# A change to a kernel

A Trainium2 kernel in Tile. Each change is traced through the code before it is run; then its result is given, and at the end why.

## The inputs

From the reference program:

~~~python
D_MODEL = 1024
BATCH = 1
SEQ = 256
DEPTH = 2
GRID_W = 64
CTX_LEN = 256
EPS = 1e-6
N_MOD = 6
F_GROUPS = 4
F_GROUP_DIM = 64
F_WIDTH = F_GROUPS * F_GROUP_DIM
NA_HEADS = 8
NA_HEAD_DIM = 64
NA_WIDTH = NA_HEADS * NA_HEAD_DIM
WIN_H = 8
WIN_W = 16
Q_BLOCK = 16
KEY_SPAN = Q_BLOCK + WIN_W
CONV_GROUPS = 4
CONV_GROUP_DIM = 64
CONV_WIDTH = CONV_GROUPS * CONV_GROUP_DIM
CONV_K = 3
N_BRANCH = 3
Q_OFF = F_WIDTH
K_OFF = Q_OFF + NA_WIDTH
V_OFF = K_OFF + NA_WIDTH
U_OFF = V_OFF + NA_WIDTH
B_OFF = U_OFF + CONV_WIDTH
C_OFF = B_OFF + CONV_WIDTH
G_OFF = C_OFF + CONV_WIDTH
PROJ_WIDTH = G_OFF + N_BRANCH * D_MODEL
SPLITS = (Q_OFF, K_OFF, V_OFF, U_OFF, B_OFF, C_OFF, G_OFF)
D_FF = 2816
N_EXPERTS = 8
TOP_K = 2
D_FF_EXPERT = 3584
N_DENSE = (DEPTH + 1) // 2
N_MOE = DEPTH // 2
kernel_name = "hybrid_fnet_natten_shortconv_moe_dit"
_drawn_inputs = setup_inputs
def setup_inputs(seed: int = 0) -> dict:
    key = jax.random.key(seed)
    ks = jax.random.split(key, 24)
    f32 = jnp.float32
    D = D_MODEL
    def nrm(k, shape, scale):
        return jax.random.normal(k, shape, f32) * scale
    return {
        "x": nrm(ks[0], (BATCH, SEQ, D), 1.0),
        "c": nrm(ks[1], (BATCH, D), 1.0),
        "ctx": nrm(ks[2], (BATCH, CTX_LEN, D), 1.0),
        "c_ctx": nrm(ks[3], (D,), 1.0),
        "norm1_g": 1.0 + nrm(ks[4], (DEPTH, D), 0.1),
        "norm2_g": 1.0 + nrm(ks[5], (DEPTH, D), 0.1),
        "w_ada": nrm(ks[6], (DEPTH, D, N_MOD * D), 0.5 * D ** -0.5),
        "b_ada": nrm(ks[7], (DEPTH, N_MOD * D), 0.01),
        "w_in": nrm(ks[8], (DEPTH, D, PROJ_WIDTH), D ** -0.5),
        "conv_w": nrm(ks[9], (DEPTH, CONV_K, CONV_WIDTH), CONV_K ** -0.5),
        "na_rpb": nrm(ks[10], (DEPTH, NA_HEADS, 2 * WIN_H - 1, 2 * WIN_W - 1), 0.1),
        "w_fourier": nrm(ks[11], (DEPTH, F_WIDTH, D), F_WIDTH ** -0.5),
        "w_na": nrm(ks[12], (DEPTH, NA_WIDTH, D), NA_WIDTH ** -0.5),
        "w_conv_out": nrm(ks[13], (DEPTH, CONV_WIDTH, D), CONV_WIDTH ** -0.5),
        "w_out": nrm(ks[14], (DEPTH, D, D), D ** -0.5),
        "ffn_w_gate": nrm(ks[15], (N_DENSE, D, D_FF), D ** -0.5),
        "ffn_w_up": nrm(ks[16], (N_DENSE, D, D_FF), D ** -0.5),
        "ffn_w_down": nrm(ks[17], (N_DENSE, D_FF, D), D_FF ** -0.5),
        "moe_router": nrm(ks[18], (N_MOE, D, N_EXPERTS), D ** -0.5),
        "moe_w_gate": nrm(ks[19], (N_MOE, N_EXPERTS, D, D_FF_EXPERT), D ** -0.5),
        "moe_w_up": nrm(ks[20], (N_MOE, N_EXPERTS, D, D_FF_EXPERT), D ** -0.5),
        "moe_w_down": nrm(ks[21], (N_MOE, N_EXPERTS, D_FF_EXPERT, D), D_FF_EXPERT ** -0.5),
        "final_g": 1.0 + nrm(ks[22], (D,), 0.1),
    }
def setup_inputs(seed=0):
    import zlib
    import numpy as np
    out = dict(_drawn_inputs(seed))
    spreads = {}
    factors = {}
    for name, (base, spread) in spreads.items():
        noise = np.random.default_rng([zlib.crc32(name.encode()), seed]).standard_normal(out[name].shape)
        drawn = base * np.exp(spread * noise) if base else spread * noise
        out[name] = jnp.asarray(drawn.astype(out[name].dtype))
    for name, factor in factors.items():
        out[name] = (out[name] * factor).astype(out[name].dtype)
    return out
~~~

## The kernel

This version passes the check below. Parts that the changes do not touch are left out, as marked.

~~~python
from contextlib import ExitStack
import numpy as np
import concourse.bass as bass
import concourse.tile as tile
from concourse import mybir
F32 = mybir.dt.float32
F32R = mybir.dt.float32r
I32 = mybir.dt.int32
U32 = mybir.dt.uint32
AF = mybir.ActivationFunctionType
ALU = mybir.AluOpType
AX = mybir.AxisListType
PE, ACT, DVE = mybir.EngineType.PE, mybir.EngineType.Activation, mybir.EngineType.DVE
TAIL = (PE, ACT)
CHAIN = {PE, DVE}
P = 128
D = 1024
KD = 8
S = 256
T = 512
L = 2
GW = 64
EPS = 1e-6
FF = 22
FF_GROUPS = ((0, 8), (8, 8), (16, 6))
NE = 8
FE = 7
NEG = -1e30
RING = 12
SCRATCH = 2048
HALVES = 5
SIDE = (0, 2, 2, 2, 2, 2, 3, 3)
SPLITS = (6, 9, 11, 13, 14, 14, 16, 16)
LAG = ((), (), (0, 1), (2,), (3, 4), (5,), (6,), (7,))
START = (("a0", 0), ("a0", 1), ("v", 0), ("a0", 2), ("a0", 3), ("qk", 2), ("a0", 4), ("a0", 5), ("v", 1), ("a0", 6), ("a0", 7), ("qk", 3))
DENSE = (("q1 k1", "f0", "f1", "A0 A1", "q2", "k2", "u0", "u1", "q3", "k3", "B0 B1", "c0", "c1", "b0", "b1", "", ""),
         ("f0", "f1 u0", "u1 q2", "k2", "A0 q3", "k3", "B0 c0", "c1 b0", "b1"))
EARLY = (("cc", (KD, 2)), ("sel2", (2,)), ("g1", (L, KD)), ("bada", (L, 48)), ("ident", (P,)))
LATER = (("g2", (L, KD)), ("gf", (KD,)), ("convw", (L, 2, 3)), ("tri", (P,)), ("iot", (P,)),
         ("router", (KD, 32)), ("sel8", (NE,)))
FOURIER = (("cd", (S,)), ("cl", (2, S)), ("nsl", (2, S)))
class Stream:
    def __init__(self, net, plan, ahead, parts, aside=0):
        self.aside = aside
        self.net, self.plan, self.ahead, self.parts = net, plan, ahead, parts
        self.units = [(i, j) for i, (_, _, nu, _, _) in enumerate(plan) for j in range(nu)]
        self.loaded, self.raws, self.halves = 0, {}, 0
        self.at, self.made, self.count, self.ready = 0, 0, 0, {}
        self.alive, self.kept, self.used = [], {}, []
        self.hold = len(self.units)
    def load(self, upto):
        nc = self.net.nc
        while self.loaded < min(upto, len(self.plan)):
            _, src, _, n, pool = self.plan[self.loaded]
            if pool is None:
                if self.halves == HALVES:
                    return
                self.halves += 1
            eng = nc.gpsimd if self.loaded < self.aside else nc.sync
            if pool is None:
                t = self.net.halves()
                for j in range(2):
                    eng.dma_start(t[j], src[:, j * D:(j + 1) * D])
            else:
                t = pool.tile([P, 2048], F32, tag="raw", name="raw")
# ... lines 66 to 68 left out
    def upto(self, n=None):
        self.hold = len(self.units) if n is None else n
        self.make()
    def make(self):
        net = self.net
        while self.made < self.hold:
            i, j = self.units[self.made]
            key, _, nu, n, _ = self.plan[i]
            whole = key[0] in ("a0", "at")
            if not whole and len(self.alive) == len(self.parts) or self.made > self.at + 8:
                return
            self.load(i + self.ahead)
            if i not in self.raws:
                return
            raw = self.raws[i]
            if whole:
                self.ready[self.made] = raw
            else:
                m = n // nu
                wh, wl = self.parts[self.count % len(self.parts)]
                h = wh.tile([P, 1024], F32R, tag="wh", name="wh")
                lo = wl.tile([P, 1024], F32R, tag="wl", name="wl")
                net.split(h[:, :m], lo[:, :m], raw[:, j * m:(j + 1) * m])
                self.ready[self.made] = (h, lo)
                self.alive.append(self.made)
                self.count += 1
            if j == nu - 1:
                del self.raws[i]
            self.made += 1
    def next(self, *key, keep=False):
        i, _ = self.units[self.at]
        assert self.plan[i][0] == key, (self.plan[i][0], key)
        self.free()
        u = self.ready.pop(self.at)
        self.halves -= self.plan[i][4] is None
        if keep:
            self.kept[id(u)] = self.at
        else:
            self.used = [self.at]
        self.at += 1
        return u
    def free(self, *units):
        for x in self.used + [self.kept.pop(id(u)) for u in units]:
            if x in self.alive:
                self.alive.remove(x)
        self.used = []
        self.make()
class Net:
    def __init__(self, nc, tc, es, a):
        self.nc, self.tc, self.a = nc, tc, a
        pool = lambda name, bufs=1, **kw: es.enter_context(tc.tile_pool(name=name, bufs=bufs, **kw))
        self.cst = pool("cst")
        self.wraw = pool("wraw", 3)
        self.wh = pool("wh", 4)
        self.wl = pool("wl", 4)
        self.ps = pool("ps", 8, space=bass.MemoryType.PSUM)
        self.tmp = pool("tmp", 2)
    def bank(self):
        return self.ps.tile([P, 512], F32, tag="ps", name="ps")
    def t2(self, dt=F32):
        return self.tmp.tile([P, T], dt, tag="t2", name="t2", bufs=5)
    def act(self, out, x, func, **kw):
        self.last = self.nc.scalar.activation(out, x, func, **kw).ins
    def after_last(self, inst):
        self.tc.add_manual_dep(inst.ins, self.last.name,
                               mybir.DependencyInfo(mybir.DependencyClass.NoSync, mybir.DependencyReason.DATA),
                               reason="table")
    def table(self, func):
        self.after_last(self.nc.scalar.preload_act_table(func))
    def split(self, h, lo, src):
        self.nc.scalar.copy(h, src)
        self.nc.vector.tensor_sub(lo, src, h.bitcast(F32))
    def mm3(self, ps, wh, wl, xh, xl, start, stop):
        nc = self.nc
        nc.tensor.matmul(ps, wh, xh, start=start, stop=False)
        nc.tensor.matmul(ps, wh, xl, start=False, stop=False)
        nc.tensor.matmul(ps, wl, xh, start=False, stop=stop)
    def unit_mm(self, todo, x, n0, n1, k0=0, nk=KD, ks=None):
        xh, xl = x
        for k in range(nk) if ks is None else ks:
            c = slice((k0 + k) * P, (k0 + k + 1) * P)
            for ps, (h, lo) in todo:
                self.mm3(ps[:, n0:n1], h[:, c], lo[:, c], xh(k)[:, n0:n1], xl(k)[:, n0:n1], k == 0, k == nk - 1)
def pairs(pool, n, name, dt, w=T, bufs=None):
    ts = [pool.tile([P, 2, w], dt, tag=f"w{w}", name=f"{name}{i}", bufs=bufs) for i in range((n + 1) // 2)]
    return lambda k: ts[k // 2][:, k % 2]
def side(l):
    if l == 0:
        blocks = iter(range(16, 48, 2))
        return [[(next(blocks), 2) for _ in range(n)] for n in SIDE]
    return [[(2 * i, 2 if i < 8 else 1)] for i in range(24)]
def make_plan(a, net):
    plan = []
    add = lambda key, src, nu=2, n=2048: plan.append((key, src, nu, n, None if key[0] == "a0" else net.wraw))
    def mixing(l, side):
        w = a["w_in"][l]
        if l == 0:
            for n, i in START:
                if n == "a0":
                    add((n, i), a["w_a0"][i], 1)
                else:
                    add((n, l), w[i])
        else:
            for n, i in (("qk", 2), ("qk", 3), ("v", 0), ("v", 1)):
                add((n, l), w[i])
        order = (("f", 6), ("qk", 4), ("u", 7), ("qk", 5), ("c", 9), ("b", 8))
        for i in (0, 1, 2, 3, 4, 5) if l == 0 else (0, 2, 1, 3, 4, 5):
            n, j = order[i]
            add((n, l), w[j])
        for m in range(KD):
            add(("gb", l), a["w_gb"][l, 2 * m])
            add(("gb", l), a["w_gb"][l, 2 * m + 1])
            for b, _ in side[m] if side else ():
                add(("at", l, b), a["w_at"][l, b // 2], 1)
        for g in range(4):
            add(("out", l), a["w_out"][l, g])
    mixing(0, side(0))
    side1 = side(1)
    for f0, nf in FF_GROUPS:
        for f in range(f0, f0 + nf):
            add(("gu",), a["w_gu"][f])
            for m, _ in side1[f]:
                add(("at", 1, m), a["w_at"][1, m // 2], 1)
        for g in range(4):
            n = 2 * nf * P
            add(("dn",), a["w_dn"][g, :, f0 * P * 2:f0 * P * 2 + n], 2, n)
            if f0 + nf == FF:
                for m, _ in side1[FF + g] if g < 2 else ():
                    add(("at", 1, m), a["w_at"][1, m // 2], 1)
    mixing(1, [])
    return plan
def expert_plan(a, pools):
    plan, n = [], 0
    steps = [(e, f) for e in range(NE) for f in range(FE)]
    for i in range(len(steps) + 1):
        srcs = []
        if i < len(steps):
            e, f = steps[i]
            srcs += [(("g", e, f), a["moe_g"][e, f, hf]) for hf in range(2)]
            srcs += [(("u", e, f), a["moe_u"][e, f, hf]) for hf in range(2)]
        if i > 0:
            e, f = steps[i - 1]
            srcs += [(("d", e, f), a["moe_d"][e, f, hf]) for hf in range(2)]
        for key, src in srcs:
            plan.append((key, src, 2, 2048, pools[n % len(pools)]))
            n += 1
    return plan
def build(nc, tc, a, out):
    with ExitStack() as es:
        net = Net(nc, tc, es, a)
        cst, tmp = net.cst, net.tmp
        st = Stream(net, make_plan(a, net), 3, [(net.wh, net.wl)] * 4)
        def packed(name, parts, pool, eng):
            sizes = [int(np.prod(sh)) for _, sh in parts]
            t = pool.tile([P, sum(sizes)], F32, name=name)
            eng.dma_start(t, a[name])
            views, o = [], 0
            for (_, sh), n in zip(parts, sizes):
# ... lines 227 to 229 left out
                if len(sh) == 3:
                    v = v.rearrange("p (a b c) -> p a b c", a=sh[0], b=sh[1])
                views.append(v)
                o += n
            return views
        cc, sel2, g1, bada, ident = packed("early", EARLY, cst, nc.scalar)
        first = ExitStack()
        ctx = first.enter_context(tc.tile_pool(name="ctx", bufs=1, reuse_waits="tile"))
        res = [p.tile([P, KD, S], F32, name=f"res{s}") for s, p in enumerate((cst, ctx))]
        def load_x(s):
            for k in range(0, KD, 4):
                nc.sync.dma_start(res[s][:, k:k + 4], a["xT"][:, s, k:k + 4])
        ones = cst.tile([P, P], F32, name="ones")
        nc.vector.memset(ones, 1.0)
        eps = cst.tile([P, 1], F32, name="eps")
        nc.vector.memset(eps, EPS)
        cs = ctx.tile([P, KD, 32], F32, name="cs")
        nc.vector.memset(cs, 0.0)
        net.act(cs[:, :, 0:2], cc, AF.Silu)
        net.table(AF.Sqrt)
        mods = [cst.tile([P, 48, 2], F32, name=f"mod{l}") for l in range(L)]
        sc0 = cst.tile([P, KD, 2], F32, name="sc0")
        def mod_first(k):
            w = st.next("a0", k)
            pm = net.bank()
            for kk in range(KD):
                q = kk % 4
                nc.tensor.matmul(pm[32 * q:32 * q + 32, :S], cs[:, kk, :], w[kk // 4][:, q * S:(q + 1) * S],
                                 start=kk < 4, stop=kk >= 4)
            row = net.t2()
            nc.scalar.copy(row[:, :S], pm[:, :S])
            return pm, row
        def mod_first_end(k, pm, row):
            pt = pm[:, S:S + 4].rearrange("p (a b) -> p a b", a=2)
            for j in range(2):
                nc.tensor.matmul(pt[:, j], row[:, j * P:(j + 1) * P], sel2, start=True, stop=True)
            nc.vector.tensor_tensor(mods[0][:, k:k + KD + 1:KD], pt,
                                    bada[:, 0, k:k + KD + 1:KD, None].to_broadcast([P, 2, 2]), op=ALU.add)
            nc.vector.scalar_tensor_tensor(sc0[:, k], mods[0][:, KD + k], 1.0,
                                           g1[:, 0, k:k + 1].to_broadcast([P, 2]), op0=ALU.add, op1=ALU.mult)
        def mod_blocks(l, m, ns, csb, junk):
            w = st.next("at", l, m)
            for j in range(2):
                for s in range(ns):
                    nc.vector.tensor_tensor_reduce(junk, w[:, j * D:(j + 1) * D], csb[s], 1.0,
                                                   bada[:, l, m + j:m + j + 1], ALU.mult, ALU.add,
                                                   mods[l][:, m + j, s:s + 1])
        def scales(l, which, g, ns=2):
            t = cst.tile([P, KD, 2], F32, name=f"sc{l}{which}")
            nc.vector.scalar_tensor_tensor(
                t[:, :, :ns], mods[l][:, (3 * which + 1) * KD:(3 * which + 2) * KD, :ns], 1.0,
                g[:, l, :, None].to_broadcast([P, KD, ns]), op0=ALU.add, op1=ALU.mult)
            return t
        acc = cst.tile([P, T], F32, name="acc")
        LAT, CTX, ALL = (0, S), (S, T), (0, T)
        lastsq = {}
        def square(k, cols):
            c = slice(*cols)
            sq = net.t2() if k else acc
            for c0 in range(cols[0], cols[1], S):
                nc.scalar.activation(sq[:, c0:c0 + S], res[c0 // S][:, k], AF.Square)
                lastsq[c0, c0 + S] = sq
            if 0 < k < KD - 1:
                nc.vector.tensor_add(acc[:, c], acc[:, c], sq[:, c])
        def rms(cols):
            pm = net.bank()
            n = (cols[1] - cols[0]) // P
            for t in range(n):
                c0 = cols[0] + t * P
                for x in (acc, lastsq[c0 // S * S, c0 // S * S + S]):
                    nc.tensor.matmul(pm[:, t:t + 1], x[:, c0:c0 + P], ones[:, 0:1], start=x is acc, stop=x is not acc)
            return root(pm[:, 0:n])
        def root(sums):
            rt = tmp.tile([P, 4], F32, tag="rt", name="rt", bufs=2)[:, :sums.shape[-1]]
            net.act(rt, sums, AF.Sqrt, bias=eps, scale=1.0 / D)
            nc.vector.reciprocal(rt, rt)
            return rt
        def spread(rt):
            n = rt.shape[-1]
            pm = net.bank()
            for t in range(n):
                nc.tensor.matmul(pm[:, t * P:(t + 1) * P], rt[:, t:t + 1].to_broadcast([P, P]), ident,
                                 start=True, stop=True)
            return pm[:, :n * P]
        R = {}
        def rstd(cols):
            R[cols[0]] = spread(rms(cols))
        def norm_chunk(l, which, sc, hx, k, *parts):
            t = net.t2()
            todo = [(cols[0] // S, slice(*cols), *(x(k)[:, cols[0]:cols[1]] for x in hx),
                     mods[l][:, 3 * which * KD + k, cols[0] // S:cols[0] // S + 1]) for cols in parts]
            with tc.high_priority() if k < 3 and LAT in parts else ExitStack():
                for s, c, _, _, _ in todo:
                    nc.vector.scalar_tensor_tensor(t[:, c], res[s][:, k], sc[:, k, s:s + 1], R[s * S],
                                                   op0=ALU.mult, op1=ALU.mult)
                for _, c, hh, _, sh in todo:
                    net.act(hh, t[:, c], AF.Identity, bias=sh)
                for _, c, hh, hl, sh in todo:
                    nc.vector.scalar_tensor_tensor(hl, t[:, c], sh, hh.bitcast(F32), op0=ALU.add, op1=ALU.subtract)
        def gated_add(l, which, m, pm, cols):
            for s in range(cols[0] // S, cols[1] // S):
                c = slice(s * S, s * S + S)
                nc.vector.scalar_tensor_tensor(
                    res[s][:, m], pm[:, c], mods[l][:, (3 * which + 2) * KD + m, s:s + 1], res[s][:, m],
                    op0=ALU.mult, op1=ALU.add)
        def project_out(l, which, unit, x, nk, m, cols, last, between=None):
            pm = net.bank()
            half = nk // 2
            net.unit_mm([(pm, unit)], x, cols[0], cols[1], 0, nk, range(half))
            if between:
                between()
            net.unit_mm([(pm, unit)], x, cols[0], cols[1], 0, nk, range(half, nk))
            gated_add(l, which, m, pm, cols)
            if last:
                square(m, cols)
        def into_norm(l, which, key, x, nk, m0):
            us = [st.next(*key, keep=True) for _ in range(2)]
            for j in range(2):
                project_out(l, which, us[j], x, nk, m0 + j, LAT, True)
            project_out(l, which, us[0], x, nk, m0, CTX, True)
            st.free(us[0])
            with tc.high_priority():
                rt = rms(LAT)
            def between():
                with tc.high_priority():
                    R[0] = spread(rt)
            project_out(l, which, us[1], x, nk, m0 + 1, CTX, True, between)
            st.free(us[1])
        later = []
        def mixing(act, den, to_gates, gate, own, l, wide, beside=None):
            last = l == L - 1
            nq = S if last else T
            streams = (0,) if last else (0, 1)
            hx = pairs(to_gates, KD, "hh", F32R), pairs(to_gates, KD, "hl", F32R)
            v = pairs(act, 4, "v", F32, T, wide)
            def project(unit, n):
                pm = net.bank()
                net.unit_mm([(pm, unit)], hx, 0, n)
                return pm
            def values(pv, unit, kk, i, ts=range(4)):
                (h, lo), k, c = unit, 2 * kk + i, slice(i * 512, i * 512 + 512)
                for t in ts:
                    r = slice(t * P, t * P + P)
                    net.mm3(pv[t], hx[0](k)[:, r], hx[1](k)[:, r], h[:, c], lo[:, c], k == 0, k == KD - 1)
            qs, ks = {}, {}
            def queries(c, pm):
                for j in range(2):
                    q = qs[2 * c + j] = den.tile([P, 2, nq], F32R, tag="q", name="q", bufs=4)
                    own, other = (slice(64 * x, 64 * x + 64) for x in (j, 1 - j))
                    near = c < 1 + l
                    for o in (own, other)[:1 + near]:
                        nc.scalar.mul(q[o, 0], pm[own, :nq], 0.125)
                    for o in (own, other)[:1 + near]:
                        nc.vector.scalar_tensor_tensor(q[o, 1], pm[own, :nq], 0.125, q[own, 0].bitcast(F32),
                                                       op0=ALU.mult, op1=ALU.subtract)
                    if not near:
                        nc.gpsimd.dma_start(q[other], q[own])
            def keys(c, pm):
                for j in range(2):
                    k = ks[2 * c + j] = den.tile([P, T], F32R, tag="k", name="k", bufs=4)
                    own, other = (slice(64 * x, 64 * x + 64) for x in (j, 1 - j))
                    nc.scalar.copy(k[own], pm[own])
                    nc.vector.tensor_sub(k[other], pm[own], k[own].bitcast(F32))
            def job_q(c):
                queries(c, project(st.next("qk", l), nq))
            def job_k(c):
                keys(c, project(st.next("qk", l), T))
            def job_f(c):
                nc.scalar.copy(zf[:, c, :nq], project(st.next("f", l), nq)[:, :nq])
            def job_u(c):
                nc.scalar.copy(zu[:, c, :nq], project(st.next("u", l), nq)[:, :nq])
            def job_c(c):
                pm = project(st.next("c", l), nq)
                u, x, w = zu[:, c], cx[:, c], later[2][:, l, c]
                nc.vector.tensor_mul(u[:, :nq], u[:, :nq], pm[:, :nq])
                nc.scalar.mul(x[:, :nq], u[:, :nq], w[:, 1:2])
                for s in streams:
                    b = s * S
                    nc.vector.scalar_tensor_tensor(x[:, b + 1:b + S], u[:, b:b + S - 1], w[:, 0:1],
                                                   x[:, b + 1:b + S], op0=ALU.mult, op1=ALU.add)
                    nc.vector.scalar_tensor_tensor(x[:, b:b + S - 1], u[:, b + 1:b + S], w[:, 2:3],
                                                   x[:, b:b + S - 1], op0=ALU.mult, op1=ALU.add)
            def job_b(c):
                pm = project(st.next("b", l), nq)
                x = cx[:, c, :nq]
                nc.vector.tensor_mul(x, x, pm[:, :nq])
                net.split(ych(c)[:, :nq], ycl(c)[:, :nq], x)
            gates = []
            def job_gate():
                pm = project(st.next("gb", l), nq)
                g = gate.tile([P, nq], F32, tag="g", name="g", bufs=3)
                net.act(g, pm[:, :nq], AF.Sigmoid)
                gates.append(g)
            abs_ = {}
            four = []
            def fourier_a(s):
                cd = four[0]
                ab = abs_[s] = act.tile([P, 2, 512], F32, tag="w512", name="ab", bufs=wide)
                for t in range(2):
                    pm = net.bank()
                    for c in range(2):
                        nc.tensor.matmul(pm[:, c * S:(c + 1) * S], zf[:, c, s * S + t * P:s * S + t * P + P],
                                         cd, start=True, stop=True)
                    nc.scalar.copy(ab[:, t], pm)
            def fourier_b(s):
                ab, (_, cl, nsl) = abs_[s], four
                pm = net.bank()
                for c in range(2):
                    for t in range(2):
                        nc.tensor.matmul(pm[:, c * S:(c + 1) * S], ab[:, t, c * S:c * S + P], cl[:, t],
                                         start=t == 0, stop=False)
                        nc.tensor.matmul(pm[:, c * S:(c + 1) * S], ab[:, t, c * S + P:c * S + 2 * P], nsl[:, t],
                                         start=False, stop=t == 1)
                for c in range(2):
                    net.split(yfh(c)[:, s * S:s * S + S], yfl(c)[:, s * S:s * S + S], pm[:, c * S:(c + 1) * S])
            prob, pts = {}, {}
            def scores(c, s, j):
                nk = T if s == 0 else S
                k0 = T - nk
                if s == 0:
                    bias = den.tile([P, 2, S], F32, tag="bias", name="bias", bufs=2)
# ... lines 451 to 457 left out
                for qt in range(2):
# ... lines 459 to 461 left out
                    m = tmp.tile([P, 4], F32, tag="sm", name="sm", bufs=6)
# ... lines 463 to 469 left out
            def turned(c, s, j):
                n = (T if s == 0 else S) // P
                pt = pts[c, s, j] = act.tile([P, 4, S], F32, tag="w512", name="pt", bufs=wide)
                for qt in range(2):
                    p = prob[c, s, j][qt]
                    tr = net.bank()
                    for i in range(n):
                        nc.tensor.transpose(tr[:, i * P:(i + 1) * P], p[:, i * P:(i + 1) * P], ident)
                    cp = nc.scalar.copy if qt == 0 else nc.vector.tensor_copy
                    cp(pt[:, :n, qt * P:(qt + 1) * P], tr[:, :n * P].rearrange("p (a b) -> p a b", b=P))
            def weighted(c, s):
                nk = T if s == 0 else S
                k0 = (T - nk) // P
                po = net.bank()
                for i in range(nk // P):
                    for j in range(2):
                        nc.tensor.matmul(po[64 * j:64 * j + 64, :S],
                                         v(k0 + i)[:, (2 * c + j) * 64:(2 * c + j) * 64 + 64],
                                         pts[c, s, j][:, i, :], start=i == 0, stop=i == nk // P - 1)
                net.split(ah(c)[:, s * S:s * S + S], al(c)[:, s * S:s * S + S], po[:, :S])
            if l == 0:
                keep = act.tile([P, 2, T], F32, tag="w512", name="keep", bufs=wide)
                def squares(s, k):
                    sq = sqs[s, k] = act.tile([P, 4, S], F32, tag="w512", name="sq", bufs=wide)
                    nc.scalar.activation(sq, res[s][:, k:k + 4], AF.Square)
                    for i in (2, 1) if k else (2,):
                        nc.vector.tensor_add(sq[:, :i], sq[:, :i], sq[:, i:2 * i])
                def sums(s, k):
                    if k == 0:
                        pr[s] = [net.bank() for _ in range(2)]
                    for t in range(2):
                        for i in range(1 if k else 2):
                            nc.tensor.matmul(pr[s][t][:, 0:1], sqs[s, k][:, i, t * P:(t + 1) * P], ones[:, 0:1],
                                             start=k == i == 0, stop=k > 0)
                def first_root(s):
                    rt = tmp.tile([P, 4], F32, tag="rt", name="rt", bufs=2)[:, :2]
                    for t in range(2):
                        net.act(rt[:, t:t + 1], pr[s][t][:, 0:1], AF.Sqrt, bias=eps, scale=1.0 / D)
                    nc.vector.reciprocal(rt, rt)
                    return rt
                def first_spread(s, rt):
                    r = R[s * S] = keep[:, 0, s * S:s * S + S]
                    nc.scalar.copy(r, spread(rt))
# ... lines 513 to 515 left out
                def take(key, n=2):
                    return [st.next(key, l, keep=True) for _ in range(n)]
                with tc.manual_schedule(engines={PE, ACT, DVE}):
                    st.upto(2)
# ... lines 520 to 567 left out
                c0 = 1
            else:
                qk = [st.next("qk", l, keep=True) for _ in range(4)]
                pb = [net.bank() for _ in range(4)]
                todo = list(zip(pb, qk))
# ... lines 573 to 589 left out
                for kk in range(4):
                    u = st.next("v", l)
                    for i in range(2):
                        values(pv, u, kk, i)
# ... lines 594 to 599 left out
            zf, zu, cx = (act.tile([P, 2, nq], F32, tag=f"w{nq}", name=n) for n in ("zf", "zu", "cx"))
            yfh, yfl = pairs(to_gates, 2, "yfh", F32R, nq), pairs(to_gates, 2, "yfl", F32R, nq)
            ych, ycl = pairs(to_gates, 2, "ych", F32R, nq), pairs(to_gates, 2, "ycl", F32R, nq)
            ah, al = pairs(to_gates, 4, "ah", F32R, nq), pairs(to_gates, 4, "al", F32R, nq)
            dense = iter(DENSE[l])
            jobs = {"q": job_q, "k": job_k, "f": job_f, "u": job_u, "c": job_c, "b": job_b,
                    "A": fourier_a, "B": fourier_b}
            def run():
                for w in next(dense).split():
                    jobs[w[0]](int(w[1]))
            run()
            prev = None
            for g in [(c, s, j) for c in range(4) for s in streams for j in range(2)]:
# ... lines 613 to 615 left out
                run()
                if prev and prev[2] == 1:
                    weighted(prev[0], prev[1])
                prev = g
# ... lines 620 to 625 left out
            if l == 0:
                csb = [den.tile([P, 2, nq], F32, tag="q", name="csb", bufs=4).rearrange("p a b -> p (a b)")
                       for _ in range(2)]
                junk = den.tile([P, D], mybir.dt.bfloat16, tag="k", name="junk", bufs=4)
                for x in range(2):
                    nc.gpsimd.dma_start(csb[x], a["cb"][:, x])
            for m in range(KD):
                for _ in range(len(gates), 3):
                    job_gate()
                br = st.next("gb", l)
                for i in (0, 2, 1):
                    x, k0, nk = branches[i]
                    pm = net.bank()
# ... lines 639 to 643 left out
                net.split(mh(m), ml(m), g)
                gates.clear()
                if l == 0:
                    if m == 0:
                        for x in range(2):
                            net.act(csb[x], csb[x], AF.Silu)
                    for b, ns in side(0)[m]:
                        mod_blocks(0, b, ns, csb, junk)
                if beside:
                    beside(m)
            return mh, ml
        def mixed(l, x, between=None):
            if l == 0:
                net.table(AF.Sqrt)
                for m in range(KD - 2):
                    project_out(l, 0, st.next("out", l), x, KD, m, ALL, True)
                into_norm(l, 0, ("out", l), x, KD, KD - 2)
            else:
                for m in range(KD):
                    project_out(l, 0, st.next("out", l), x, KD, m, LAT, True)
                    if m:
                        between(m - 1)
                between(KD - 1)
        def ffn(act, csb, junk, l):
            side1 = side(1)
            sc = scales(l, 1, later[0])
            hx = pairs(act, KD, "hh", F32R), pairs(act, KD, "hl", F32R)
            for f0, nf in FF_GROUPS:
                ih, il = pairs(act, nf, "ih", F32R), pairs(act, nf, "il", F32R)
                for f in range(f0, f0 + nf):
                    pg, pu = net.bank(), net.bank()
                    if f == 0:
                        ug, uu = [st.next("gu", keep=True) for _ in range(2)]
                        for i, cols in enumerate((LAT, CTX)):
                            for k in range(KD):
                                norm_chunk(l, 1, sc, hx, k, cols)
                                net.unit_mm([(pg, ug), (pu, uu)], hx, *cols, ks=(k,))
                                if cols == LAT and k == 2:
                                    rstd(CTX)
                                if cols == CTX and k == 3:
                                    net.table(AF.Silu)
                        st.free(ug, uu)
                    else:
                        net.unit_mm([(pg, st.next("gu"))], hx, 0, T)
                        net.unit_mm([(pu, st.next("gu"))], hx, 0, T)
                    sg = net.t2()
                    net.act(sg, pg, AF.Silu)
                    if f == 0:
                        for x in csb:
                            net.after_last(nc.scalar.activation(x, x, AF.Silu))
                    if f == FF - 1:
                        net.table(AF.Sqrt)
                    nc.vector.tensor_mul(sg, sg, pu)
                    net.split(ih(f - f0), il(f - f0), sg)
                    for m, ns in side1[f]:
                        mod_blocks(1, m, ns, csb, junk)
                end = f0 + nf == FF
                for m in range(KD - 2 if end else KD):
                    project_out(l, 1, st.next("dn"), (ih, il), nf, m, ALL, end)
                    if end and m in (1, 3):
                        for b, ns in side1[FF + m // 2]:
                            mod_blocks(1, b, ns, csb, junk)
                if end:
                    into_norm(l, 1, ("dn",), (ih, il), nf, KD - 2)
        with tc.tile_pool(name="den", bufs=1) as den, tc.tile_pool(name="act", bufs=22) as act:
            net.halves = lambda: [act.tile([P, 2, T], F32, tag=f"w{T}", name="a0").rearrange("p a b -> p (a b)")
                                  for _ in range(2)]
            st.load(1)
            for s in range(2):
                load_x(s)
            mixed(0, mixing(act, den, act, den, act, 0, 22))
        g2, gf, convw, tri, iot, router, sel8 = later
        late = lambda **kw: tc.tile_pool(reuse_waits="tile", **kw)
        with late(name="adm", bufs=1) as adm, late(name="ffn", bufs=24) as act:
            csb = adm.tile([P, 2, D], F32, name="csb")
            nc.gpsimd.dma_start(csb, a["cb"])
            junk = adm.tile([P, D], mybir.dt.bfloat16, name="junk")
            ffn(act, [csb[:, s] for s in range(2)], junk, 0)
        route_pool = es.enter_context(late(name="route", bufs=1, side="right"))
        route = Route(net, route_pool, res[0], mods[1], router, ident, ones, eps)
        with late(name="own", bufs=8, side="right") as own:
            with late(name="den1", bufs=1) as den, late(name="act1", bufs=3) as act, late(name="tog", bufs=8) as tog:
                x = mixing(act, den, tog, tog, own, 1, 6, route.shifts)
            first.close()
            more = lambda **kw: es.enter_context(late(**kw))
            ring = [more(name=f"ring{i}", bufs=1) for i in range(RING)]
            pre = more(name="pre", bufs=1)
            pools = ring + [net.wraw] * 3
            parts = [(net.wh, net.wl)] * 4
# ... lines 733 to 738 left out
        class Sums:
            def __init__(self):
                net.table(AF.Sqrt)
                self.banks = [net.bank() for _ in range(2)]
            def square(self, k):
                if k % 2 == 0:
                    self.sq = net.t2()
                sq = self.sq[:, k % 2 * S:k % 2 * S + S]
                nc.scalar.activation(sq, res[0][:, k], AF.Square)
                for t in range(2):
                    nc.tensor.matmul(self.banks[t][:, 0:1], sq[:, t * P:(t + 1) * P], ones[:, 0:1],
                                     start=k == 0, stop=k == KD - 1)
            def finish(self):
                rt = mo.tile([P, 2], F32, tag="frt", name="frt")
                for t in range(2):
                    nc.scalar.activation(rt[:, t:t + 1], self.banks[t][:, 0:1], AF.Sqrt, bias=eps, scale=1.0 / D)
                nc.vector.reciprocal(rt, rt)
                rb = spread(rt)
                o = pre.tile([P, KD, S], F32, tag="y", name="o")
                for k in range(0, KD, 2):
                    for j in range(2):
                        nc.vector.scalar_tensor_tensor(o[:, k + j], res[0][:, k + j], gf[:, k + j:k + j + 1], rb,
                                                       op0=ALU.mult, op1=ALU.mult)
                    nc.sync.dma_start(out[:, k:k + 2], o[:, k:k + 2])
# ... lines 763 to 766 left out
class Route:
    def __init__(self, net, pool, res, mods, router, ident, ones, eps):
        self.net, self.pool, self.res, self.mods, self.router = net, pool, res, mods, router
        self.ident, self.ones, self.eps = ident, ones, eps
        self.bias = pool.tile([P, NE], F32, name="bias")
    def shifts(self, k):
        net, nc = self.net, self.net.nc
        if k == 0:
            self.pb = net.bank()
        t = net.t2()[:, :P]
        nc.vector.tensor_scalar(t, self.ones, self.mods[:, 3 * KD + k, 0:1], None, op0=ALU.mult)
        nc.tensor.matmul(self.pb[:, :NE], t, self.router[:, k, :NE], start=k == 0, stop=k == KD - 1)
        if k == KD - 1:
            nc.vector.tensor_copy(self.bias, self.pb[:, :NE])
    def start(self, pre, sc):
        self.sc = sc
        self.x = pre.tile([P, KD, S], F32, tag="y", name="x")
    def chunk(self, k):
        net, nc = self.net, self.net.nc
# ... lines 786 to 799 left out
def experts(net, pre, mo, res, mods, route, rt, ident, ones, tri, iot, sel8):
    nc = net.nc
    rows = [pre.tile([P, 2, D], F32R, name=n) for n in ("rh", "rl")]
    def split_rows(q):
        for t in range(2):
            h, lo = (x[:, t, q * 512:(q + 1) * 512] for x in rows)
            nc.scalar.activation(h, route.rows[t][q], AF.Copy, scale=rt[:, t:t + 1])
            nc.vector.scalar_tensor_tensor(lo, route.rows[t][q], rt[:, t:t + 1], h.bitcast(F32),
                                           op0=ALU.mult, op1=ALU.subtract)
    xs = [mo.tile([P, KD, S], F32R, name=n) for n in ("xh", "xl")]
    def choose(e, base):
        of = mo.tile([P, 2, 2, P], F32R, tag="of", name="of")
        for i in range(2):
            for t in range(2):
                p = pos[:, t, e + i:e + i + 1]
                if base:
                    pb = mo.tile([P, 1], F32, tag="pb", name="pb", bufs=4)
                    nc.vector.tensor_scalar(pb, p, -float(base), None, op0=ALU.add)
                    p = pb
                nc.vector.tensor_scalar(of[:, t, i], iot, p, sel[:, t, e + i:e + i + 1],
                                        op0=ALU.is_equal, op1=ALU.mult)
        return of
    with net.tc.manual_schedule(engines=CHAIN):
        part = net.t2()
# ... lines 824 to 827 left out
        lg = mo.tile([P, 2, NE], F32, name="lg")
# ... lines 829 to 831 left out
        top = mo.tile([P, 2, 8], F32, name="top")
        idx = mo.tile([P, 2, 8], U32, name="idx")
        idf = mo.tile([P, 2, 8], F32, name="idf")
        m1 = mo.tile([P, 2, NE], F32, name="m1")
        sel = mo.tile([P, 2, NE], F32, name="sel")
# ... lines 837 to 851 left out
        pos = mo.tile([P, 2, NE], F32, name="pos")
# ... lines 853 to 855 left out
    def rest():
        w = mo.tile([P, 4, 2], F32, name="tw")
# ... lines 858 to 871 left out
        m = mo.tile([P, 1], F32, name="m")
        nc.vector.tensor_reduce(m, pc[:, :NE], axis=AX.X, op=ALU.max)
        nc.vector.tensor_copy(most, m)
    gate = mo.tile([P, 2, NE], F32, name="gate")
    most = mo.tile([P, 1], I32, name="most")
# ... lines 877 to 893 left out
    def prepare_end(e, of):
        of = of[:, :, e % 2].bitcast(F32)
        pm = net.bank()
        for t in range(2):
            nc.tensor.transpose(pm[:, t * P:(t + 1) * P], of[:, t], ident)
        for t in range(2):
            nc.tensor.matmul(pm[:, 2 * P:2 * P + 1], of[:, t], gate[:, t, e:e + 1], start=t == 0, stop=t == 1)
        oht = mo.tile([P, S], F32R, tag="oht", name="oht", bufs=2)
        nc.vector.tensor_copy(oht, pm[:, :S])
        gs = mo.tile([P, 1], F32, tag="gs", name="gs", bufs=2)
        nc.vector.tensor_copy(gs, pm[:, 2 * P:2 * P + 1])
        return oht, gs
    def run(st, base, Sums):
        steps = [(e, f) for e in range(NE) for f in range(FE)]
        py, sg, parts, ends = {}, {}, {}, {}
# ... lines 909 to 926 left out
        def turn(e, f):
            pt = net.bank()
            for j in range(4):
                nc.tensor.transpose(pt[:, j * P:(j + 1) * P], sg[e, f][:, j * P:(j + 1) * P], ident)
            ih, il = net.t2(F32R), net.t2(F32R)
            net.split(ih, il, pt)
            parts[e, f] = ih, il
# ... lines 934 to 949 left out
        def scatter(e, n):
            if n == 0:
                y[e] = pre.tile([P, 2, D], F32R, tag="y", name="y")
            (yh, yl), (_, gs) = (y[e][:, 0], y[e][:, 1]), ends[e]
            m = 256 if e == NE - 1 else 512
            for i in range(0, 512, m):
                c, src = slice(n * 512 + i, n * 512 + i + m), py[e][n][:, i:i + m]
                nc.scalar.activation(yh[:, c], src, AF.Copy, scale=gs)
                nc.vector.scalar_tensor_tensor(yl[:, c], src, gs, yh[:, c].bitcast(F32),
                                               op0=ALU.mult, op1=ALU.subtract)
        def add(e, n):
            oht, _ = ends[e]
            for q in (2 * n, 2 * n + 1):
                pm = net.bank()
                for j in range(2):
                    c = slice((2 * q + j) * P, (2 * q + j + 1) * P)
                    o = pm[:, j * S:(j + 1) * S]
                    nc.tensor.matmul(o, y[e][:, 0, c], oht, start=True, stop=False)
                    nc.tensor.matmul(o, y[e][:, 1, c], oht, start=False, stop=True)
                for j in range(2):
                    k = 2 * q + j
                    nc.vector.scalar_tensor_tensor(
                        res[:, k], pm[:, j * S:(j + 1) * S], mods[:, 5 * KD + k, 0:1], res[:, k],
                        op0=ALU.mult, op1=ALU.add)
# ... lines 974 to 1006 left out
def layout(i):
# ... lines 1008 to 1022 left out
    def units(w):
        k = w.shape[0] // P
        return w.reshape(k, P, -1, P).transpose(2, 1, 0, 3).reshape(-1, P, k * P)
    def paired(u):
        return c(u.reshape(-1, 2, P, u.shape[-1]).transpose(0, 2, 1, 3).reshape(-1, P, 2 * u.shape[-1]))
# ... lines 1028 to 1071 left out
    a["sel8"] = np.tile(np.eye(32, NE, dtype=f), (4, 1))
    a["tri"] = np.triu(np.ones((P, P), f), 1)
    a["iot"] = np.tile(np.arange(P, dtype=f), (P, 1))
# ... lines 1075 to 1077 left out
def kernel(**inputs):
# ... lines 1079 to 1083 left out
    for name, x in layout(inputs).items():
        arrays[f"in_{name}"] = x
        aps[name] = nc.dram_tensor(f"in_{name}", x.shape, mybir.dt.from_np(x.dtype), kind="ExternalInput").ap()
    out = nc.dram_tensor("out_0", (P, KD, S), F32, kind="ExternalOutput").ap()
# ... lines 1088 to 1093 left out
~~~

## The check

Each version is built for the chip and then run in the instruction-level simulator with its race detector on. The run must end, and the outputs must be finite and agree with the reference within bounds. A version can fail by a data race, a semaphore race, a deadlock, NaN or inf, wrong values, a read of memory that it has not written, or a refusal by the build. The simulator fills memory that was never written with NaN and refuses most reads of bytes that still belong to an earlier tile. Tile gives a tile its slot at its first write; tiles of one tag take their slots in the order in which the code first writes them, while other ready work may be reordered; a deadlock over slots is found when the kernel is built.

## Change 1, to the kernel above

~~~diff
--- before.py
+++ after.py
@@ -29,7 +29,7 @@
 RING = 12
 SCRATCH = 2048
 HALVES = 5
-SIDE = (0, 2, 2, 2, 2, 2, 3, 3)
+SIDE = ((0, 1, 2, 1, 1, 1, 1, 2), (1, 1, 1, 0))
 SPLITS = (6, 9, 11, 13, 14, 14, 16, 16)
 LAG = ((), (), (0, 1), (2,), (3, 4), (5,), (6,), (7,))
 START = (("a0", 0), ("a0", 1), ("v", 0), ("a0", 2), ("a0", 3), ("qk", 2), ("a0", 4), ("a0", 5), ("v", 1), ("a0", 6), ("a0", 7), ("qk", 3))
@@ -152,15 +152,20 @@
 def pairs(pool, n, name, dt, w=T, bufs=None):
     ts = [pool.tile([P, 2, w], dt, tag=f"w{w}", name=f"{name}{i}", bufs=bufs) for i in range((n + 1) // 2)]
     return lambda k: ts[k // 2][:, k % 2]
-def side(l):
-    if l == 0:
-        blocks = iter(range(16, 48, 2))
-        return [[(next(blocks), 2) for _ in range(n)] for n in SIDE]
-    return [[(2 * i, 2 if i < 8 else 1)] for i in range(24)]
+def sides():
+    first = iter([(0, b, 2) for b in range(16, 48, 2)])
+    merge, out = ([[next(first) for _ in range(n)] for n in x] for x in SIDE)
+    ffn = [[(1, 2 * i, 2 if i < 8 else 1)] for i in range(24)]
+    for i, x in enumerate(first):
+        ffn[3 * i + 2].append(x)
+    return merge, out, ffn
 def make_plan(a, net):
     plan = []
     add = lambda key, src, nu=2, n=2048: plan.append((key, src, nu, n, None if key[0] == "a0" else net.wraw))
-    def mixing(l, side):
+    def more(pieces):
+        for l, b, _ in pieces:
+            add(("at", l, b), a["w_at"][l, b // 2], 1)
+    def mixing(l, merge, out):
         w = a["w_in"][l]
         if l == 0:
             for n, i in START:
@@ -178,24 +183,22 @@
         for m in range(KD):
             add(("gb", l), a["w_gb"][l, 2 * m])
             add(("gb", l), a["w_gb"][l, 2 * m + 1])
-            for b, _ in side[m] if side else ():
-                add(("at", l, b), a["w_at"][l, b // 2], 1)
+            more(merge[m])
         for g in range(4):
             add(("out", l), a["w_out"][l, g])
-    mixing(0, side(0))
-    side1 = side(1)
+            more(out[g])
+    merge, out, side = sides()
+    mixing(0, merge, out)
     for f0, nf in FF_GROUPS:
         for f in range(f0, f0 + nf):
             add(("gu",), a["w_gu"][f])
-            for m, _ in side1[f]:
-                add(("at", 1, m), a["w_at"][1, m // 2], 1)
+            more(side[f])
         for g in range(4):
             n = 2 * nf * P
             add(("dn",), a["w_dn"][g, :, f0 * P * 2:f0 * P * 2 + n], 2, n)
-            if f0 + nf == FF:
-                for m, _ in side1[FF + g] if g < 2 else ():
-                    add(("at", 1, m), a["w_at"][1, m // 2], 1)
-    mixing(1, [])
+            if f0 + nf == FF and g < 2:
+                more(side[FF + g])
+    mixing(1, [[]] * KD, [[]] * 4)
     return plan
 def expert_plan(a, pools):
     plan, n = [], 0
@@ -267,7 +270,8 @@
                                     bada[:, 0, k:k + KD + 1:KD, None].to_broadcast([P, 2, 2]), op=ALU.add)
             nc.vector.scalar_tensor_tensor(sc0[:, k], mods[0][:, KD + k], 1.0,
                                            g1[:, 0, k:k + 1].to_broadcast([P, 2]), op0=ALU.add, op1=ALU.mult)
-        def mod_blocks(l, m, ns, csb, junk):
+        def mod_blocks(l, m, ns):
+            csb, junk = net.csb
             w = st.next("at", l, m)
             for j in range(2):
                 for s in range(ns):
@@ -629,6 +633,7 @@
                 junk = den.tile([P, D], mybir.dt.bfloat16, tag="k", name="junk", bufs=4)
                 for x in range(2):
                     nc.gpsimd.dma_start(csb[x], a["cb"][:, x])
+                net.csb = csb, junk
             for m in range(KD):
                 for _ in range(len(gates), 3):
                     job_gate()
@@ -647,8 +652,8 @@
                     if m == 0:
                         for x in range(2):
                             net.act(csb[x], csb[x], AF.Silu)
-                    for b, ns in side(0)[m]:
-                        mod_blocks(0, b, ns, csb, junk)
+                    for x in sides()[0][m]:
+                        mod_blocks(*x)
                 if beside:
                     beside(m)
             return mh, ml
@@ -657,6 +662,9 @@
                 net.table(AF.Sqrt)
                 for m in range(KD - 2):
                     project_out(l, 0, st.next("out", l), x, KD, m, ALL, True)
+                    if m % 2:
+                        for y in sides()[1][m // 2]:
+                            mod_blocks(*y)
                 into_norm(l, 0, ("out", l), x, KD, KD - 2)
             else:
                 for m in range(KD):
@@ -664,8 +672,8 @@
                     if m:
                         between(m - 1)
                 between(KD - 1)
-        def ffn(act, csb, junk, l):
-            side1 = side(1)
+        def ffn(act, l):
+            side = sides()[2]
             sc = scales(l, 1, later[0])
             hx = pairs(act, KD, "hh", F32R), pairs(act, KD, "hl", F32R)
             for f0, nf in FF_GROUPS:
@@ -689,20 +697,20 @@
                     sg = net.t2()
                     net.act(sg, pg, AF.Silu)
                     if f == 0:
-                        for x in csb:
+                        for x in net.csb[0]:
                             net.after_last(nc.scalar.activation(x, x, AF.Silu))
                     if f == FF - 1:
                         net.table(AF.Sqrt)
                     nc.vector.tensor_mul(sg, sg, pu)
                     net.split(ih(f - f0), il(f - f0), sg)
-                    for m, ns in side1[f]:
-                        mod_blocks(1, m, ns, csb, junk)
+                    for x in side[f]:
+                        mod_blocks(*x)
                 end = f0 + nf == FF
                 for m in range(KD - 2 if end else KD):
                     project_out(l, 1, st.next("dn"), (ih, il), nf, m, ALL, end)
                     if end and m in (1, 3):
-                        for b, ns in side1[FF + m // 2]:
-                            mod_blocks(1, b, ns, csb, junk)
+                        for x in side[FF + m // 2]:
+                            mod_blocks(*x)
                 if end:
                     into_norm(l, 1, ("dn",), (ih, il), nf, KD - 2)
         with tc.tile_pool(name="den", bufs=1) as den, tc.tile_pool(name="act", bufs=22) as act:
@@ -718,7 +726,8 @@
             csb = adm.tile([P, 2, D], F32, name="csb")
             nc.gpsimd.dma_start(csb, a["cb"])
             junk = adm.tile([P, D], mybir.dt.bfloat16, name="junk")
-            ffn(act, [csb[:, s] for s in range(2)], junk, 0)
+            net.csb = [csb[:, s] for s in range(2)], junk
+            ffn(act, 0)
         route_pool = es.enter_context(late(name="route", bufs=1, side="right"))
         route = Route(net, route_pool, res[0], mods[1], router, ident, ones, eps)
         with late(name="own", bufs=8, side="right") as own:
~~~

### Trace

1. The diff, hunk by hunk.
 - `SIDE` becomes a pair: nine merge-phase and three out-phase counts.
 - `side(l)` becomes `sides()`, returning `merge, out, ffn`; leftover layer-0 pieces go to `ffn[3 * i + 2]`.
 - `make_plan` gains `more(pieces)`; it emits `("at", l, b)` entries after `gb`, `out`, `gu` and `dn` entries.
 - `mod_blocks` drops two arguments and reads `net.csb`.
 - `mixing` sets `net.csb = csb, junk` (den pool, tags q and k) and walks `sides()[0][m]`.
 - `mixed` runs pieces of `sides()[1]` after odd m.
 - `ffn` loses two arguments, takes `net.csb`, and runs `sides()[2]`.
 - The build body sets `net.csb` from the `adm` tiles. No PSUM tag or shape changes.

2. Distribution of the sixteen layer-0 pieces, `range(16, 48, 2)`.
 - Merge counts (0,1,2,1,1,1,1,2) add to 9: m=1 gets 16; m=2 gets 18, 20; m=3 gets 22; m=4 gets 24; m=5 gets 26; m=6 gets 28; m=7 gets 30, 32.
 - Out counts (1,1,1,0) take 34, 36, 38.
 - The generator over `SIDE` unpacks into exactly two lists, and `first` still holds 40, 42, 44, 46.
 - `enumerate(first)` places 40 at `ffn[2]`, 42 at `ffn[5]`, 44 at `ffn[8]` and 46 at `ffn[11]`.
 - Each piece writes columns b and b+1 of `mods[0]`. All sixteen are emitted once.

3. Does the stream's key assertion still hold? `assert self.plan[i][0] == key` compares the plan's order with consumption.
 - In the merge phase, `more(merge[m])` follows two `gb` sources, or four units: three gates and one `br`. The code takes three `job_gate` units, then `br`, then the pieces.
 - In the out phase, source g gives units m=2g and 2g+1; the code runs `out[m // 2]` after odd m, so m=1, 3, 5 take 34, 36, 38. `out[3]` is empty, matching `into_norm`, which takes the last two units with nothing between.
 - In the ffn, f=2 has `[(1, 4, 2), (0, 40, 2)]` in both plan and loop. Entries 22 and 23 follow `dn` g=0 and g=1, consumed at m=1 and m=3.
 The orders agree, so no assertion fires on the printed lines.

4. Are `net.csb` and `junk` valid at each use?
 - Merge: the DMAs fill `csb` and Silu is applied at m=0, before the first piece at m=1.
 - Out: `mixed(0, mixing(...))` runs inside the `den` and `act` pool contexts, so those tiles are still open; no printed out-phase line allocates tag q or k.
 - Ffn: `net.csb` is replaced before `ffn(act, 0)`. Silu runs at f=0 on both halves, and pieces at f=0 follow it.
 Layer 0 and layer 1 both need the same Silu'd condition rows, so sharing serves both. The new names each have a writer.

5. Are operands of the moved instructions legal? `mod_blocks` still issues `tensor_tensor_reduce` on VectorE, SBUF inputs all on 128 partitions, output `mods[l][:, m + j, s:s + 1]`. The operand kinds are those of the old call, at the same start partition 0, so the quadrant hazard that the Trainium skill describes under "VectorE: DVE Perf Modes" has nothing to act on. Pool growth is nil: no new tile appears.

6. Who writes each range of `mods[0]`, and before which read?
 - Columns 0..15: `mod_first_end` writes `k` and `k+8` for k=0..7.
 - Columns 16..23, gate of the mixing branch: pieces 16, 18, 20, 22, done by merge m=3. First read is `gated_add(0, 0, 0, ...)` in `mixed`. Closed.
 - Columns 24..31, shift: pieces 24, 26, 28, 30, done by merge m=7. Read in `norm_chunk(l, 1, ...)`. Closed.
 - Columns 32..39, scale: 32 in merge, 34, 36, 38 by out m=5. `scales(l, 1, later[0])` reads `mods[0][:, 32:40]` at the head of `ffn`. Closed.
 - Columns 40..47, the ffn gate: pieces at f=2, 5, 8, 11.

7. When is the ffn gate first read? `gated_add` reads `mods[l][:, (3 * which + 2) * KD + m, s:s + 1]`; with which=1 that is column 40+m.
 The question is whether all eight columns exist at the first `dn` pass. `FF_GROUPS = ((0, 8), (8, 8), (16, 6))`, so the first group runs f=0..7 and then `for m in range(KD - 2 if end else KD)` with `end` false: m=0..7.
 - m=0, 1 read 40, 41, written at f=2. m=2, 3 read 42, 43, written at f=5.
 - m=4 reads column 44 for s=0 and s=1. Piece 44 sits at `ffn[8]`, which belongs to the second group, so `mod_blocks(0, 44, 2)` is issued after this read. m=5 meets the same with 45.
 - m=6, 7 read 46, 47; piece 46 sits at `ffn[11]`.
 `gated_add` runs once per group, not only in the last one, so the first group needs the entire gate.

8. Could scheduling or another writer save it? Dependencies come from the order in which the code issues accesses: the later write to column 44 waits on the earlier read, not the reverse, so reordering cannot move the write ahead. In the old code all sixteen pieces (0+2+2+2+2+2+3+3 = 16) were finished in the merge loop. No printed line initialises `mods`: it is a plain `cst.tile([P, 48, 2], ...)` with no memset, and in the pieces `bada` enters only as an operand of the reduction. Left-out parts cannot be checked, but the printed writers cover 0..15 and the pieces only. `cst` holds `mods` for the whole kernel, so the bytes read are ones never written.

9. Last places. The moved DVE work adds no semaphore by hand. `[[]] * KD` is only read, so aliasing is harmless. The `x` reassigned in the merge loop is rebound by `x, k0, nk = branches[i]` before each use, and `mixed` uses `y`, leaving its argument `x` intact.

10. Weighing. Only the gate order fails, and on every schedule: at the first group's m=4, VectorE uses `mods[0][:, 44, 0:1]` as a scalar with no earlier writer. The forecast is a read of never-written memory. The NaN fill would otherwise spread into `res` as the second face of the same fault, so NaN is the runner-up label. No build refusal or deadlock was found ahead of it.

Verdict before the run: it reads memory that it has not written, or goes out of bounds (chance of passing: 3 in 100).

### Result

The version read memory that it had not written, or went out of bounds.

~~~text
RuntimeError: Attempt to read data for sbuf tensor mod0_88 (id: 12) accessed memory that's uninitialized
~~~

## Trying a fix

Step 7 already found this fault. The message's `mod0_88` is an instance of the tile `mod0`, that is `mods[0]`; its 88 and the id 12 name no column. The first group's `gated_add` needs columns 44 to 47, while `ffn[3 * i + 2]` puts pieces 44 and 46 at f=8 and f=11.

~~~diff
--- before.py
+++ after.py
@@ -158,5 +158,5 @@
     ffn = [[(1, 2 * i, 2 if i < 8 else 1)] for i in range(24)]
     for i, x in enumerate(first):
-        ffn[3 * i + 2].append(x)
+        ffn[2 * i + 1].append(x)
     return merge, out, ffn
 def make_plan(a, net):
~~~

Pieces 40, 42, 44 and 46 now fall at f=1, 3, 5 and 7, all inside `(0, 8)`, so columns 40 to 47 are written before the first `dn` read. Plan and loop both take the list from `sides()`, so the key order still agrees. The `at` pair before `dn` at f=7 is a new neighbour for the three `wraw` slots; merge m=7 has the same pattern before `out`. A slot deadlock or a fault hidden behind this one is the small remaining risk. Chance of passing: 91 in 100.

The patched version passed the check.

The run confirms that with pieces 40, 42, 44 and 46 at f=1, 3, 5 and 7 the simulator refuses no unwritten read on the path it ran, and that the new `at` pair before `dn` at f=7 causes no slot deadlock; the patched version was not run on a chip. The patch cures the fault and gives up only the later places, f=8 and f=11 included.

## Why change 1 failed

The deciding rule comes from the code: each gate column must be written before its first `gated_add`, and dependencies follow the order in which the code issues accesses. Before the change the merge loop wrote all sixteen pieces, so `ffn` began with the whole gate. By the code, a chip (not run) would scale the projection in `pm` by whatever bytes lay there and add the product to `res`, so it would be harmed too.

The trace in hindsight. The forecast was right, for the right cause. Step 7 decided it: it noticed that `gated_add` runs once per group, so the first group already needs columns 40 to 47. Step 2's distribution and step 8's check for another writer support it.

Step 1 is false in "nine merge-phase and three out-phase counts": the tuples hold eight and four counts, whose sums are 9 and 3. Step 2 has the sums right, so nothing later suffers.

Step 8 left open whether an unprinted line initialises `mods`; the message settles that some bytes of it were unwritten when read. The patched version keeps `net.csb`, `sides()`, `more` and both tuples of `SIDE`, so its pass supports steps 3 and 4, which cleared stream order and tile lifetime. The NaN that step 10 ranked second was not seen.

To carry over. When producer work is spread later over a loop that consumes in groups, compare each producer's new position with the first read of what it writes. An accumulation scaled per group reads every gate column already in the first group.
